# Even mixer: natural token order in hT, and plain fp32 DFT and inverse DFT matmuls in place of three-pass F32R ones

A Trainium2 kernel in Tile, reviewed for correctness before it was run.

## The reference

~~~python
import math
import jax
import jax.numpy as jnp
from jax import lax
import numpy as np
D_MODEL = 1024
BATCH = 1
SEQ = 256
DEPTH = 2
CTX_LEN = 256
GRID_W = 64
N_EVEN = (DEPTH + 1) // 2
N_ODD = DEPTH // 2
ALPHA = (2.0 * DEPTH) ** 0.25
BETA = (8.0 * DEPTH) ** -0.25
N_MOD = 9
D_FF = 2816
LN_EPS = 1e-6
D_FOURIER = D_MODEL // 2
FOURIER_GROUPS = 8
D_HYENA = D_MODEL // 2
HY_ORDER = 2
HY_SHORT = 3
HY_EMB = 33
HY_HID = 64
HY_FAST_DECAY = 0.3
HY_SLOW_DECAY = 1.5
HY_TARGET = 1e-2
EV_IN = D_FOURIER + (HY_ORDER + 1) * D_HYENA
CHUNK = 64
GLA_HEADS = 4
GLA_DK = D_MODEL // 16
GLA_DV = D_MODEL // 8
GLA_RANK = 16
GLA_TAU = 16.0
D_GLA = GLA_HEADS * GLA_DV
HG_HEADS = 4
HG_D = 128
D_HG = HG_HEADS * HG_D
OD_SIZES = (GLA_HEADS * GLA_DK, GLA_HEADS * GLA_DK, D_GLA, D_GLA, GLA_RANK, GLA_RANK,
            D_HG, D_HG, D_HG, D_HG, D_HG)
OD_IN = sum(OD_SIZES)
kernel_name = 'hybrid_fourier_hyena_gla_hgrn2_prefix_dit'
def _split(p, sizes):
    idx = np.cumsum(np.array(sizes))[:-1].tolist()
    return jnp.split(p, idx, axis=-1)
def _ln(x):
    xf = x.astype(jnp.float32)
    mu = jnp.mean(xf, axis=-1, keepdims=True)
    var = jnp.mean(jnp.square(xf - mu), axis=-1, keepdims=True)
    return (xf - mu) * lax.rsqrt(var + LN_EPS)
def _modulate(x, shift, scale):
    return (_ln(x) * (1.0 + scale) + shift).astype(x.dtype)
def _post_ln(x, y, g, b):
    z = ALPHA * x.astype(jnp.float32) + y.astype(jnp.float32)
    return (_ln(z) * g + b).astype(x.dtype)
def _rms_heads(o, g):
    of = o.astype(jnp.float32)
    return of * lax.rsqrt(jnp.mean(jnp.square(of), axis=-1, keepdims=True) + LN_EPS) * g
def _ffn_sublayer(x, shift, scale, gate, w_in, w_out, g, b):
    a, u = jnp.split(_modulate(x, shift, scale) @ w_in, 2, axis=-1)
    y = (jax.nn.silu(a) * u) @ w_out
    return _post_ln(x, 0.5 * gate * y, g, b)
def _fourier_mix(a):
    B, L, C = a.shape
    ag = a.astype(jnp.float32).reshape(B, L, FOURIER_GROUPS, C // FOURIER_GROUPS)
    y = jnp.fft.fft2(ag, axes=(1, 3), norm='ortho').real
    return y.reshape(B, L, C).astype(a.dtype)
def _short_conv(u, w, b):
    up = jnp.pad(u, ((0, 0), (1, 1), (0, 0)))
    return up[:, :-2] * w[0] + up[:, 1:-1] * w[1] + up[:, 2:] * w[2] + b
def _hyena_filters(L, w1, b1, w2, b2, w3, freq):
    f32 = jnp.float32
    t = jnp.linspace(0.0, 1.0, L, dtype=f32)[:, None]
    bands = (HY_EMB - 1) // 2
    fr = jnp.linspace(1e-4, bands - 1, bands, dtype=f32)[None, :]
    idx = jnp.arange(L, dtype=f32)[:, None]
    w = 2.0 * math.pi * idx * fr / L
    z = jnp.concatenate([t, jnp.cos(w), -jnp.sin(w)], axis=-1)
    hdn = jnp.sin(freq * (z @ w1 + b1))
    hdn = jnp.sin(freq * (hdn @ w2 + b2))
    h = (hdn @ w3).astype(f32).reshape(L, 2, HY_ORDER, D_HYENA)
    deltas = jnp.abs(jnp.linspace(math.log(HY_TARGET) / HY_SLOW_DECAY,
                                  math.log(HY_TARGET) / HY_FAST_DECAY, D_HYENA, dtype=f32))
    h = h * jnp.exp(-t * deltas)[:, None, None, :]
    fwd, bwd = h[:, 0], h[:, 1]
    k = jnp.concatenate([fwd, jnp.zeros((1, HY_ORDER, D_HYENA), f32), jnp.flip(bwd[1:], axis=0)], axis=0)
    return k / (jnp.sum(jnp.abs(k), axis=0, keepdims=True) + 1e-6)
def _fft_conv(z, k):
    L = z.shape[1]
    Z = jnp.fft.rfft(z, n=2 * L, axis=1)
    K = jnp.fft.rfft(k, n=2 * L, axis=0)
    return jnp.fft.irfft(Z * K[None], n=2 * L, axis=1)[:, :L]
def _hyena(u, conv_w, conv_b, w1, b1, w2, b2, w3, freq, skip):
    L = u.shape[1]
    u = _short_conv(u, conv_w, conv_b)
    v, x1, x2 = jnp.split(u, 3, axis=-1)
    k = _hyena_filters(L, w1, b1, w2, b2, w3, freq)
    z = v.astype(jnp.float32)
    z = x1 * (_fft_conv(z, k[:, 0]) + z * skip[0])
    z = x2 * (_fft_conv(z, k[:, 1]) + z * skip[1])
    return z.astype(u.dtype)
def _even_mixer(h, w_in, w_out, conv_w, conv_b, w1, b1, w2, b2, w3, freq, skip):
    p = h @ w_in
    a, u = p[..., :D_FOURIER], p[..., D_FOURIER:]
    y = jnp.concatenate([_fourier_mix(a), _hyena(u, conv_w, conv_b, w1, b1, w2, b2, w3, freq, skip)], axis=-1)
    return y @ w_out
def _chunked_gla(q, k, v, g, s0):
    dt = v.dtype
    B, L, H, dk = q.shape
    dv = v.shape[-1]
    n = L // CHUNK
    blk = lambda a: a.astype(jnp.float32).reshape(B, n, CHUNK, H, a.shape[-1])
    q, k, v, g = blk(q), blk(k), blk(v), blk(g)
    G = jnp.cumsum(g, axis=2)
    G_last = G[:, :, -1:]
    q_in = q * jnp.exp(G)
    k_in = k * jnp.exp(-G)
    k_out = k * jnp.exp(G_last - G)
    att = jnp.einsum('bnihd,bnjhd->bnhij', q_in, k_in)
    upto_self = jnp.tril(jnp.ones((CHUNK, CHUNK), dtype=bool))
    att = jnp.where(upto_self, att, 0.0)
    o_intra = jnp.einsum('bnhij,bnjhv->bnihv', att, v)
    def step(S, inp):
        qc, kc, vc, dc = inp
        o = jnp.einsum('bihd,bhdv->bihv', qc, S)
        S = dc[..., None] * S + jnp.einsum('bjhd,bjhv->bhdv', kc, vc)
        return S, o
    xs = (jnp.moveaxis(q_in, 1, 0), jnp.moveaxis(k_out, 1, 0), jnp.moveaxis(v, 1, 0),
          jnp.moveaxis(jnp.exp(G_last[:, :, 0]), 1, 0))
    S, o_inter = lax.scan(step, s0.astype(jnp.float32), xs)
    o = o_intra + jnp.moveaxis(o_inter, 0, 1)
    return o.reshape(B, L, H, dv).astype(dt), S
def _final_state(k, v, g):
    G = jnp.cumsum(g.astype(jnp.float32), axis=1)
    w = jnp.exp(G[:, -1:] - G)
    return jnp.einsum('blhd,blhv->bhdv', k.astype(jnp.float32) * w, v.astype(jnp.float32))
def _flip(a):
    return jnp.flip(a, axis=1)
def _scan_two_way(lat, ctx, need_ctx_out):
    q, kf, gf, kb, gb, v = lat
    cq, ckf, cgf, ckb, cgb, cv = ctx
    B, _, H, dk = kf.shape
    dv = v.shape[-1]
    if need_ctx_out:
        s0 = jnp.zeros((B, H, dk, dv), jnp.float32)
        co_f, sf = _chunked_gla(cq, ckf, cv, cgf, s0)
        co_b, sb = _chunked_gla(_flip(cq), _flip(ckb), _flip(cv), _flip(cgb), s0)
        co = co_f + _flip(co_b)
    else:
        sf = _final_state(ckf, cv, cgf)
        sb = _final_state(_flip(ckb), _flip(cv), _flip(cgb))
        co = None
    o_f, _ = _chunked_gla(q, kf, v, gf, sf)
    o_b, _ = _chunked_gla(_flip(q), _flip(kb), _flip(v), _flip(gb), sb)
    return o_f + _flip(o_b), co
def _odd_mixer(h, hc, w_in, w_out, a_up, a_b, gla_g, lb, hg_g, need_ctx_out):
    B, L, _ = h.shape
    rows = L // GRID_W
    def to_col(a):
        return a.reshape((B, rows, GRID_W) + a.shape[2:]).swapaxes(1, 2).reshape(a.shape)
    def from_col(a):
        return a.reshape((B, GRID_W, rows) + a.shape[2:]).swapaxes(1, 2).reshape(a.shape)
    def features(u):
        lead = u.shape[:2]
        heads = lambda a, H: a.reshape(lead + (H, -1))
        qc, kc, vc, rc, af, ab, qd, ffl, fbl, idd, gd = _split(u @ w_in, OD_SIZES)
        q = heads(qc, GLA_HEADS) * (GLA_DK ** -0.5)
        k = heads(kc, GLA_HEADS)
        v = heads(vc, GLA_HEADS)
        gf = heads(jax.nn.log_sigmoid((af @ a_up[0] + a_b[0]).astype(jnp.float32)) / GLA_TAU, GLA_HEADS)
        gb = heads(jax.nn.log_sigmoid((ab @ a_up[1] + a_b[1]).astype(jnp.float32)) / GLA_TAU, GLA_HEADS)
        ff = lb + (1.0 - lb) * jax.nn.sigmoid(ffl.astype(jnp.float32))
        fb = lb + (1.0 - lb) * jax.nn.sigmoid(fbl.astype(jnp.float32))
        gla = (q, k, gf, k, gb, v)
        hg = (heads(qd, HG_HEADS), heads(1.0 - ff, HG_HEADS), heads(jnp.log(ff), HG_HEADS),
              heads(1.0 - fb, HG_HEADS), heads(jnp.log(fb), HG_HEADS), heads(idd, HG_HEADS))
        return gla, hg, heads(rc, GLA_HEADS), heads(gd, HG_HEADS)
    lat_gla, lat_hg, r, g = features(h)
    ctx_gla, ctx_hg, rc, gc = features(hc)
    o_gla, co_gla = _scan_two_way(lat_gla, ctx_gla, need_ctx_out)
    o_hg, co_hg = _scan_two_way(tuple(to_col(a) for a in lat_hg), ctx_hg, need_ctx_out)
    o_hg = from_col(o_hg)
    def readout(og, oh, r_, g_):
        yg = _rms_heads(og, gla_g) * jax.nn.silu(r_.astype(jnp.float32))
        yh = _rms_heads(oh.astype(jnp.float32) * jax.nn.sigmoid(g_.astype(jnp.float32)), hg_g)
        y = jnp.concatenate([yg.reshape(og.shape[:2] + (D_GLA,)), yh.reshape(oh.shape[:2] + (D_HG,))], axis=-1)
        return y.astype(h.dtype) @ w_out
    y = readout(o_gla, o_hg, r, g)
    yc = readout(co_gla, co_hg, rc, gc) if need_ctx_out else None
    return y, yc
def setup_inputs(seed: int = 0) -> dict:
    key = jax.random.key(seed)
    ks = iter(jax.random.split(key, 28))
    D = D_MODEL
    def nrm(shape, scale):
        return jax.random.normal(next(ks), shape, jnp.float32) * scale
    return {
        'x': nrm((BATCH, SEQ, D), 1.0),
        'c': nrm((BATCH, D), 1.0),
        'ctx': nrm((BATCH, CTX_LEN, D), 1.0),
        'c_ctx': nrm((D,), 1.0),
        'mod_w': nrm((DEPTH, D, N_MOD * D), D ** -0.5),
        'mod_b': nrm((DEPTH, N_MOD * D), 0.02),
        'ffn_w_in': nrm((DEPTH, 2, D, 2 * D_FF), D ** -0.5),
        'ffn_w_out': nrm((DEPTH, 2, D_FF, D), D_FF ** -0.5 * BETA),
        'ln_g': 1.0 + nrm((DEPTH, 3, D), 0.02),
        'ln_b': nrm((DEPTH, 3, D), 0.02),
        'ev_w_in': nrm((N_EVEN, D, EV_IN), D ** -0.5),
        'ev_w_out': nrm((N_EVEN, D_FOURIER + D_HYENA, D), (D_FOURIER + D_HYENA) ** -0.5 * BETA),
        'hy_conv_w': nrm((N_EVEN, HY_SHORT, 3 * D_HYENA), HY_SHORT ** -0.5),
        'hy_conv_b': nrm((N_EVEN, 3 * D_HYENA), 0.02),
        'hy_w1': nrm((N_EVEN, HY_EMB, HY_HID), HY_EMB ** -0.5),
        'hy_b1': nrm((N_EVEN, HY_HID), 0.02),
        'hy_w2': nrm((N_EVEN, HY_HID, HY_HID), HY_HID ** -0.5),
        'hy_b2': nrm((N_EVEN, HY_HID), 0.02),
        'hy_w3': nrm((N_EVEN, HY_HID, 2 * HY_ORDER * D_HYENA), HY_HID ** -0.5),
        'hy_freq': 1.0 + nrm((N_EVEN, HY_HID), 0.02),
        'hy_skip': nrm((N_EVEN, HY_ORDER, D_HYENA), 1.0),
        'od_w_in': nrm((N_ODD, D, OD_IN), D ** -0.5),
        'od_w_out': nrm((N_ODD, D_GLA + D_HG, D), (D_GLA + D_HG) ** -0.5 * BETA),
        'gla_a_up': nrm((N_ODD, 2, GLA_RANK, GLA_HEADS * GLA_DK), GLA_RANK ** -0.5),
        'gla_a_b': nrm((N_ODD, 2, GLA_HEADS * GLA_DK), 0.02),
        'gla_norm_g': 1.0 + nrm((N_ODD, GLA_DV), 0.02),
        'hg_lb': nrm((DEPTH, D_HG), 0.1),
        'hg_norm_g': 1.0 + nrm((N_ODD, HG_D), 0.02),
    }
def reference(x, c, ctx, c_ctx, mod_w, mod_b, ffn_w_in, ffn_w_out, ln_g, ln_b,
              ev_w_in, ev_w_out, hy_conv_w, hy_conv_b, hy_w1, hy_b1, hy_w2, hy_b2, hy_w3, hy_freq, hy_skip,
              od_w_in, od_w_out, gla_a_up, gla_a_b, gla_norm_g, hg_lb, hg_norm_g):
    B = x.shape[0]
    sm = jax.nn.softmax(hg_lb.astype(jnp.float32), axis=0)
    lower_bounds = jnp.cumsum(sm, axis=0) - sm[0]
    xc = ctx
    for i in range(DEPTH):
        last = i == DEPTH - 1
        odd = i % 2 == 1
        ctx_used = odd or not last
        j = i // 2
        m = (jax.nn.silu(c) @ mod_w[i] + mod_b[i]).reshape(B, N_MOD, 1, D_MODEL)
        mc = (jax.nn.silu(c_ctx) @ mod_w[i] + mod_b[i]).reshape(N_MOD, D_MODEL)
        x = _ffn_sublayer(x, m[:, 0], m[:, 1], m[:, 2], ffn_w_in[i, 0], ffn_w_out[i, 0], ln_g[i, 0], ln_b[i, 0])
        if ctx_used:
            xc = _ffn_sublayer(xc, mc[0], mc[1], mc[2], ffn_w_in[i, 0], ffn_w_out[i, 0], ln_g[i, 0], ln_b[i, 0])
        h = _modulate(x, m[:, 3], m[:, 4])
        if odd:
            hc = _modulate(xc, mc[3], mc[4])
            y, yc = _odd_mixer(h, hc, od_w_in[j], od_w_out[j], gla_a_up[j], gla_a_b[j], gla_norm_g[j],
                               lower_bounds[i], hg_norm_g[j], not last)
        else:
            ev = (ev_w_in[j], ev_w_out[j], hy_conv_w[j], hy_conv_b[j], hy_w1[j], hy_b1[j],
                  hy_w2[j], hy_b2[j], hy_w3[j], hy_freq[j], hy_skip[j])
            y = _even_mixer(h, *ev)
            yc = _even_mixer(_modulate(xc, mc[3], mc[4]), *ev) if not last else None
        x = _post_ln(x, m[:, 5] * y, ln_g[i, 1], ln_b[i, 1])
        x = _ffn_sublayer(x, m[:, 6], m[:, 7], m[:, 8], ffn_w_in[i, 1], ffn_w_out[i, 1], ln_g[i, 2], ln_b[i, 2])
        if not last:
            xc = _post_ln(xc, mc[5] * yc, ln_g[i, 1], ln_b[i, 1])
            xc = _ffn_sublayer(xc, mc[6], mc[7], mc[8], ffn_w_in[i, 1], ffn_w_out[i, 1], ln_g[i, 2], ln_b[i, 2])
    return x
_drawn_inputs = setup_inputs
def setup_inputs(seed=0):
    import zlib
    import numpy as np
    out = dict(_drawn_inputs(seed))
    spreads = {}
    factors = {'ctx': 2.955,
     'hy_conv_b': 6.292,
     'hy_b1': 8.0,
     'hy_b2': 8.0,
     'hy_freq': 8.0,
     'gla_a_b': 8.0,
     'gla_norm_g': 8.0,
     'hg_lb': 5.137,
     'hg_norm_g': 8.0}
    for name, (base, spread) in spreads.items():
        noise = np.random.default_rng([zlib.crc32(name.encode()), seed]).standard_normal(out[name].shape)
        drawn = base * np.exp(spread * noise) if base else spread * noise
        out[name] = jnp.asarray(drawn.astype(out[name].dtype))
    for name, factor in factors.items():
        out[name] = (out[name] * factor).astype(out[name].dtype)
    return out
~~~

## The kernel before

This version passed the check below.

Parts that the change does not touch are left out, as marked.

~~~python
from contextlib import ExitStack
import numpy as np
import concourse.bass as bass
import concourse.tile as tile
from concourse import mybir
from concourse._compat import with_exitstack
F32 = mybir.dt.float32
F32R = mybir.dt.float32r
BF16 = mybir.dt.bfloat16
I32 = mybir.dt.int32
AF = mybir.ActivationFunctionType
ALU = mybir.AluOpType
PSUM = bass.MemoryType.PSUM
DRAM = bass.MemoryType.DRAM
P = 128
D = 1024
KD = D // P
L = 256
NT = 4
T = 512
FF = 2816
KF = FF // P
ALPHA = 4.0 ** 0.25
EPS = 1e-6
MAGIC = 12582912.0
TWO_PI = 2.0 * np.pi
# ... lines 27 to 29 left out
PI_F = float(np.nextafter(np.float32(np.pi), np.float32(0)))
GATE_ROW = {(0, 2): 0, (0, 5): 1, (0, 8): 2, (1, 2): 3, (1, 5): 4, (1, 8): 5}
COL_OF = {0: 0, 1: 1, 3: 2, 4: 3, 6: 4, 7: 5}
class Stream:
    def __init__(self, nc, pool, tag, bufs, spare, ahead_load, ahead_split):
# ... lines 35 to 38 left out
        self.ahead_load, self.ahead_split = ahead_load, ahead_split
    def add(self, src, split=True, spare=False, pool=False):
        self.units.append((src, split, spare, pool))
    def load_to(self, i):
        while self.n_load <= min(i, len(self.units) - 1):
# ... lines 44 to 47 left out
            else:
                w = self.pool.tile([P, 1024], F32, tag=self.tag, name=f"{self.tag}{j}", bufs=self.bufs)
# ... lines 50 to 52 left out
    def split_to(self, i):
        while self.n_split <= min(i, len(self.units) - 1):
# ... lines 55 to 57 left out
            if split:
# ... lines 59 to 61 left out
                else:
                    hi = self.pool.tile([P, 1024], F32R, tag="whi", name=f"whi{j}")
                    lo = self.pool.tile([P, 1024], F32R, tag="wlo", name=f"wlo{j}")
# ... lines 65 to 78 left out
G = {}
SEEN = {}
# ... lines 81 to 87 left out
FL = Flags()
ORDER = """
X M M h R h X M F F M M h M m M p0 M h R p0 M p0 X h W h p1 m p1 p0 f p1 X f f F m M m f M M f m M p1 M M f p0 p1 m m w m m f m R m m t00 w f R t00 F x x p2 p3 t10 t10 c f x p2 p3 x m p2 p2 m f m p3 t20 m m p2 f t20 f f x m p3 M w c x m m f t30 t30 f w m f f m m p3 m t01 t01 x x t31 t11 t21 x t11 t21 x t31 w x x d0 d0 f x x d2 R f x d1 d2 d2 R w x d1 d0 d3 d1
"""
EVEN = """
# ... lines 93 to 96 left out
def kernel_body(ctx: ExitStack, tc: tile.TileContext, a, out, stop=None):
    nc = tc.nc
    pe, act, dve, gp, sy = nc.tensor, nc.scalar, nc.vector, nc.gpsimd, nc.sync
    cp = ctx.enter_context(tc.tile_pool(name="cp", bufs=1))
    wp = ctx.enter_context(tc.tile_pool(name="wp", bufs=3))
    sp = ctx.enter_context(tc.tile_pool(name="sp", bufs=31))
    hp = ctx.enter_context(tc.tile_pool(name="hp", bufs=1))
    tp = ctx.enter_context(tc.tile_pool(name="tp", bufs=4))
    ps = ctx.enter_context(tc.tile_pool(name="ps", bufs=8, space=PSUM))
    dp = ctx.enter_context(tc.tile_pool(name="dp", bufs=1, space=DRAM))
    ctx.enter_context(tc.manual_schedule())
    count = [0]
    def S(shape, dt=F32, name="s"):
        count[0] += 1
        return sp.tile(shape, dt, tag="s", name=f"{name}{count[0]}")
    def H(shape, dt=F32, name="h"):
        count[0] += 1
        return tp.tile(shape, dt, tag="h", name=f"{name}{count[0]}", bufs=5)
    def Q(shape, name="q", dt=F32):
        count[0] += 1
        return tp.tile(shape, dt, tag="q", name=f"{name}{count[0]}", bufs=24)
    def PS(name="ps"):
        count[0] += 1
        return ps.tile([P, 512], F32, tag="ps", name=f"{name}{count[0]}")
# ... lines 121 to 163 left out
    ident = cp.tile([P, P], F32, name="ident")
    sel = cp.tile([P, 2, 4], F32, name="sel")
    modb = cp.tile([P, 2, 9, 2, 8], F32, name="modb")
    ones = cp.tile([P, P], F32, name="ones")
    mhalf = cp.tile([P, 1], F32, name="mhalf")
    modc = cp.tile([P, 2, 6, 2, 8], F32, name="modc")
    cst = cp.tile([P, 8, 32], F32, name="cst")
    cc = cp.tile([P, 8, 2], F32, name="cc")
    gate_d = dp.tile([6, 2, D], F32, name="gate_d")
    kf_d = dp.tile([2, 2, P, 2, 512], F32, name="kf_d")
    def split(dst_hi, dst_lo, src, lo_eng=None):
        act.copy(dst_hi, src)
        (lo_eng or dve).tensor_tensor(dst_lo, src, dst_hi.bitcast(F32), op=ALU.subtract)
    def rpow(dst, var, eps, scale=1.0):
        n = var.shape[-1]
        t = Q([P, n], name="rp")
# ... lines 180 to 219 left out
    X = {}
# ... lines 221 to 253 left out
    def post_ln(t, y, gate, g, b, ax, eps, fine=False):
# ... lines 255 to 269 left out
        if not v1:
# ... lines 271 to 275 left out
            x1 = S([P, D], name="x")
            dve.scalar_tensor_tensor(z, z, mv[:, 0:1], g, op0=ALU.subtract, op1=ALU.mult)
            yield
            if v2:
# ... lines 280 to 296 left out
        elif key[0] == "z":
            act.activation(x1, x1, AF.Copy, scale=rstd)
            gp.tensor_tensor(x1, x1, b, op=ALU.add)
        else:
            dve.scalar_tensor_tensor(x1, x1, rstd, b, op0=ALU.mult, op1=ALU.add)
# ... lines 302 to 327 left out
    def new_hT():
        t = hp.tile([P, KD, 2, T], F32R, tag="hT", name=f"hT{count[0]}")
        for k in range(KD):
            hT[k] = t[:, k]
        hT["all"] = t
    def transposed(g, xn):
        pt = PS("ptr")
        for i in range(4):
            pe.transpose(pt[:, P * i:P * i + P], xn[:, P * (4 * g + i):P * (4 * g + i) + P], ident)
        return pt
    def to_hT(t, g, xn, l, m, pt=None, eng=None):
        s = t // 2
        if pt is None:
            pt = transposed(g, xn)
            yield
        odd = (t + g) % 2
        if not eng:
            eng = g_(f"{key[0]}e{t}{g}", odd), g_(f"{key[0]}l{t}{g}", odd)
        hm = H([P, 4, P], name="hm")
        for i in range(4):
            k = 4 * g + i
            sc, sh = modc[:, l, COL_OF[m + 1], s, k:k + 1], modc[:, l, COL_OF[m], s, k:k + 1]
            if eng[0]:
                dve.tensor_scalar(hm[:, i], pt[:, P * i:P * i + P], sc, sh, op0=ALU.mult, op1=ALU.add)
            else:
                act.activation(hm[:, i], pt[:, P * i:P * i + P], AF.Identity, bias=sh, scale=sc)
        yield
        dst = hT["all"][:, 4 * g:4 * g + 4, :, P * t:P * t + P]
        if (l, m) == (0, 3):
            dst = dst.rearrange("p k c (e i) -> p k c e i", e=2)
            hm = hm.rearrange("p k (i e) -> p k e i", e=2)
        split(dst[:, :, 0], dst[:, :, 1], hm, gp if eng[1] else dve)
        yield
    pend = {}
    def close(t, y, gate, g, b, ax, eps, nxt, late=False, fine=False):
        yield from post_ln(t, y, gate, g, b, ax, eps, fine)
        if nxt is None:
            return
        xn = {}
        yield from norm(t, xn)
        if "all" not in hT:
            new_hT()
        tr = zipped(to_hT(t, 0, xn[t], *nxt), to_hT(t, 1, xn[t], *nxt))
        if late:
            pend[t] = tr
        else:
            yield from tr
    def due(t):
        if t in pend:
            run(pend.pop(t))
    def mm3(o, wh, wl, xh, xl, start, stop):
        pe.matmul(o, lhsT=wh, rhs=xh, start=start, stop=False)
        pe.matmul(o, lhsT=wh, rhs=xl, start=False, stop=False)
        pe.matmul(o, lhsT=wl, rhs=xh, start=False, stop=stop)
    def fm_unit(o, view=lambda x: x):
        hi, lo = ws.get()
        for k in range(KD):
            mm3(o, hi[:, P * k:P * k + P], lo[:, P * k:P * k + P], view(hT[k][:, 0, :]), view(hT[k][:, 1, :]), k == 0, k == KD - 1)
    def tok_mm(y, w, lhs, k, t, nk):
        hh, hl = lhs(k, t)
        for h in range(2):
            c = slice(512 * h, 512 * h + 512)
            mm3(y[h], hh, hl, w[0][:, c], w[1][:, c], k == 0, k == nk - 1)
    def tok_out(lhs, nk, tiles, fill=None, tail=0, done=None, cuts=None, hmajor=False):
        cols = {t: [slice(0, 512), slice(512, 1024)] for t in tiles}
# ... lines 393 to 395 left out
        def mm(t, w, k, i):
            hh, hl = lhs(k, t)
            c = cols[t][i]
            mm3(y[t][i], hh, hl, w[0][:, c], w[1][:, c], k == 0, k == nk - 1)
        for k in range(nk - tail):
            w = ws.get()
# ... lines 402 to 423 left out
    def tm_mm(y, w, kp, t):
        for kk in range(2):
            k = 2 * kp + kk
            c = slice(512 * kk, 512 * kk + 512)
            x = hT[k][:, :, P * t:P * t + P]
            mm3(y, x[:, 0], x[:, 1], w[0][:, c], w[1][:, c], k == 0, k == KD - 1)
    def tm_head(tiles, done, n=1):
        w = {}
# ... lines 432 to 461 left out
    def warm(n):
        wm = PS("wm")
        for _ in range(n):
            pe.matmul(wm[:, 0:P], lhsT=ones, rhs=ones, start=True, stop=True)
    def to_features(dst, pairs, h):
        yield
        pt = PS("pt")
        for f in range(2 * len(pairs)):
            pe.transpose(pt[:, P * f:P * f + P], h[:, P * f:P * f + P], ident)
        yield
        for n, b in enumerate(pairs):
            split(b[:, :, 0, dst], b[:, :, 1, dst], pt[:, 256 * n:256 * n + 256].rearrange("p (k t) -> p k t", k=2))
        yield
    TAIL = 6
    def queue_ffn(l, i):
        for kp in range(4):
            ws.add(a["ffn_head"][l, i, kp], True, True, FL.get(f"w{kp}", kp == 3) if l + i == 0 else g_(f"q{l}{i}h{kp}", kp % 2))
        for f in range(2, KF):
            for au in range(2):
                ws.add(a["ffn_in"][l, i, f, au], True, False, au == 1)
        for s in range(2):
            for k in range(KF):
                ws.add(a["ffn_out"][l, i, P * k:P * k + P, :], True, s == 1 and KF - TAIL <= k < KF - 1, g_(f"q{l}{i}o{k}", int(k % 2 == 1 and k < KF - 3)) if s and k > 11 else k % 2)
    def ffn(l, i, extra=(), head=None):
        hs = [{0: S([P, 2, 2, L], F32R, name="hh")} for s in range(2)]
        def done(t, y):
# ... lines 488 to 490 left out
            return to_features(slice(P * (t % 2), P * (t % 2) + P), [hs[t // 2][0]], h)
        todo = (head or tm_head)(range(NT), done)
        bg.extend(extra)
        for f in range(2, KF):
# ... lines 495 to 497 left out
            if f == 5 and stop == "head":
                return hs
            pa, pu = PS("pa"), PS("pu")
            fm_unit(pa)
            if todo:
                run(todo)
                todo = None
            step(1)
            fm_unit(pu)
            step(1 + f % 2)
            sa = H([P, T], name="sa")
            act.activation(sa, pa, AF.Silu)
            dve.tensor_tensor(sa, sa, pu, op=ALU.mult)
            for s in range(2):
                h = hs[s][f // 2][:, f % 2]
                split(h[:, 0], h[:, 1], sa[:, L * s:L * s + L], gp)
        return hs
    def ffn_close(l, i, hs, nxt):
# ... lines 516 to 531 left out
        flush()
        hT.clear()
        k0 = key[0] = f"c{l}{i}"
        bg.append(alternate(closing(0, y[0]), closing(1, y[1])))
        def done(t, y):
# ... lines 537 to 539 left out
            if t == 3:
                flush()
            bg.append(closing(t, y, True))
            now.append(t)
        def fill(k):
            if now:
                step(g_(f"{k0}s3", 1))
            elif k >= KF - TAIL:
                step(g_(f"{k0}s2", 1))
            else:
                if k % 2:
                    hs[1].pop(k // 2)
                if k >= KF - TAIL - 3:
                    ws.split_spare(ws.pos + g_(f"{k0}b{KF - TAIL - k}", 1))
                step(g_(f"{k0}s1", 2) if k > g_(f"{k0}s0", 2) else 1)
        now = []
        tok_out(lhs, KF, (2, 3), fill, TAIL, done)
    cw = cp.tile([P, 12, 4], F32, name="cw")
    def load_consts(src, name):
        _, m, _, n = src.shape
        r = S([P, m, 2, n], name="raw")
        sy.dma_start(out=r, in_=src)
        yield
        t = S([P, m, 2, 2, n], F32R, name=name)
        split(t[:, :, 0], t[:, :, 1], r, gp)
        yield t
    def sin_layer(dst, pin, bias, freq):
        v = H([dst.shape[0], L], name="sv")
        dve.tensor_scalar(v, pin, bias, freq, op0=ALU.add, op1=ALU.mult)
        n = H([dst.shape[0], L], name="sn")
        yield
        dve.tensor_scalar(n, v, 1.0 / TWO_PI, MAGIC, op0=ALU.mult, op1=ALU.add)
        dve.tensor_scalar_add(n, n, -MAGIC)
        yield
        for c in (PI2_HI, PI2_MID, PI2_LO):
            dve.scalar_tensor_tensor(v, n, -c, v, op0=ALU.mult, op1=ALU.add)
        dve.tensor_scalar(v, v, PI_F, -PI_F, op0=ALU.min, op1=ALU.max)
        act.activation(dst, v, AF.Sin)
        yield
    def filter_operands():
        misc = S([P, 1024], name="misc")
        zt, w1, w2, hc = misc[0:33, 0:L], misc[0:33, 256:320], misc[0:64, 320:448], misc[:, 448:451]
        hd = misc[:, 512:1024].rearrange("p (i t) -> p i t", i=2)
# ... lines 583 to 588 left out
        yield win
        dft = S([P, 2, 2, P], name="dft")
        sy.dma_start(out=dft, in_=a["dft"])
        yield dft
        sy.dma_start(out=w3[:, 1], in_=a["hy_w3"][:, 1])
        skip = S([P, 2, 512], name="skip")
# ... lines 595 to 597 left out
    def filter_hidden(zt, w1, w2, hd, hc):
        for i, w, x, n in ((0, w1, zt, 64), (1, w2, hd[0:64, 0], P)):
            p1 = PS("p1")
            pe.matmul(p1[0:n, 0:L], lhsT=w, rhs=x, start=True, stop=True)
            yield from sin_layer(hd[0:n, i], p1[0:n, 0:L], hc[0:n, i:i + 1], hc[0:n, 2:3])
    def spectrum(o, hd, w3, win, cs, skip, T=None):
        early, T = T is not None, T or S
        sd, ab, s2 = [], [], []
        def lin(tt):
            pf = [PS("pf") for _ in range(2)]
            for dr in range(2):
                r = slice(64 * dr, 64 * dr + 64)
                pe.matmul(pf[dr], lhsT=hd[r, 1, tt:L:2], rhs=w3[r, o], start=True, stop=True)
            return pf
        def norm1():
            pn = PS("pn")
            for n in range(4):
                for j in range(4):
                    pe.matmul(pn[32 * j:32 * j + 32, 0:P], lhsT=ones[:, 0:32], rhs=ab[n // 2][:, n % 2, P * j:P * j + P],
                              start=n == 0, stop=n == 3, tile_position=(0, 32 * j))
            ab.clear()
            return pn
        def product(c, e):
            pk = PS("pk")
            mm3(pk, cs[:, c, 0, e], cs[:, c, 1, e], sd[e][0][:, c], sd[e][1][:, c], True, True)
            return pk
        def scale():
            pr = PS("pr")
            for j in range(4):
                pe.matmul(pr[:, P * j:P * j + P], lhsT=eb[:, j], rhs=rc, start=True, stop=True)
            rs = H([P, 512], name="rs")
            act.copy(rs, pr)
            return rs
        lins = [lin(0)]
# ... lines 632 to 635 left out
        for tt in range(2):
# ... lines 637 to 642 left out
            if tt == 0:
                gp.memset(fb[0:1, 1], 0.0)
            yield
            s2.append(T([P, 2, 512], name="s2"))
            ab.append(T([P, 2, 512], name="ab"))
            (gp if not early or FL.get(f"s2{tt}", 1) else dve).tensor_tensor(s2[tt][:, 1], fb[:, 0], fb[:, 1], op=ALU.subtract)
            dve.tensor_tensor(s2[tt][:, 0], fb[:, 0], fb[:, 1], op=ALU.add)
            if early and FL.get(f"ab{tt}", 1):
# ... lines 651 to 658 left out
            for c in range(2):
                split(sd[tt][0][:, c], sd[tt][1][:, c], s2[tt][:, c], (gp if FL.get(f"fl{tt}{c}", c) else dve) if early else (gp if c else dve))
            yield
        if not early:
# ... lines 663 to 669 left out
        for j in range(4):
            dve.tensor_scalar_mul(eb[:, j], ones, ident[:, 32 * j:32 * j + 1])
        yield
        todo = [(c, e) for c in range(2) for e in range(2)]
# ... lines 674 to 683 left out
        for c, e in todo:
            pk = pks.pop((c, e), None) or product(c, e)
            if e == 0:
                kk = T([P, 2, 512], name="kk")
                dve.tensor_tensor(kk[:, 0], pk, rs, op=ALU.mult)
                if c == 0:
                    gp.tensor_tensor(kk[:, 0], kk[:, 0], skip()[:, o], op=ALU.add)
            else:
                dve.tensor_tensor(kk[:, 1], pk, rs, op=ALU.mult)
# ... lines 693 to 697 left out
    def combine(o, c, kk):
        d = H([P, 512], name="kd")
        gp.tensor_tensor(d, *((kk[:, 1], kk[:, 0]) if c else (kk[:, 0], kk[:, 1])), op=ALU.subtract)
        sy.dma_start(out=kf_d[o, c, :, 1], in_=d)
        yield
        gp.tensor_tensor(kk[:, 0], kk[:, 0], kk[:, 1], op=ALU.add)
        sy.dma_start(out=kf_d[o, c, :, 0], in_=kk[:, 0])
        yield
# ... lines 706 to 712 left out
    def queue_even():
        for kp in range(4):
            ws.add(a["ev_tm"][kp], True, True, g_(f"qeh{kp}", kp % 2))
        for f in range(12):
            ws.add(a["ev_in"][f], True, False, g_(f"qei{f}", 0))
        for k in range(KD):
            ws.add(a["ev_out"][P * k:P * k + P, :], True, k < 5, g_(f"qeo{k}", 0))
    def even_mixer():
        consts = {n: load_consts(a[n], n) for n in ("four_t", "four_f", "dft", "idft")}
        for c in consts.values():
            next(c)
        at = {}
        def done_a(t, y):
            at[t] = S([P, 2, 512], F32R, name="at")
            split(at[t][:, 0], at[t][:, 1], y)
        tm_head(range(NT), done_a)
        def conv(g):
            for i in range(4):
                if i % 2 == 0:
                    pair = S([P, 2, T], name="cv")
                pu = PS("pu")
                fm_unit(pu.rearrange("p (e t i) -> p e t i", e=2, t=NT),
                        lambda x: x.rearrange("p (t e i) -> p e t i", e=2, t=NT))
                pv = pu.rearrange("p (e s i) -> p e s i", e=2, s=2)
                w = cw[:, 4 * g + i, :]
                u = pair[:, i % 2].rearrange("p (e s i) -> p e s i", e=2, s=2)
                act.activation(u, pv, AF.Identity, bias=w[:, 3:4], scale=w[:, 1:2])
                for d, o, c in ((u[:, 0], pv[:, 1], 2), (u[:, 1], pv[:, 0], 0),
                                (u[:, 0, :, 1:], pv[:, 1, :, :-1], 0), (u[:, 1, :, :-1], pv[:, 0, :, 1:], 2)):
                    dve.scalar_tensor_tensor(d, o, w[:, c:c + 1], d, op0=ALU.mult, op1=ALU.add)
                cv[g].append(pair[:, i % 2])
                yield
        cv = [[], [], []]
        z, z2, kf, ys = {}, {}, {}, {}
        xg = [{}, {}]
        def tok_major(g):
            for t in range(NT):
                pt = PS("pt")
                c = 2 * (t % 2) + t // 2
                for f in range(4):
                    pe.transpose(pt[:, P * f:P * f + P], cv[g][f][:, P * c:P * c + P], ident)
                if g == 0:
                    z[t] = S([P, 2, 512], F32R, name="z")
                    split(z[t][:, 0], z[t][:, 1], pt)
                else:
                    x = xg[g - 1]
                    if t % 2 == 0:
                        x[t // 2] = S([P, 2, 512], name="xg")
                    if g_(f"ex{g}{t}", 0):
                        dve.tensor_copy(x[t // 2][:, t % 2], pt)
                    else:
                        act.copy(x[t // 2][:, t % 2], pt)
                if t == NT - 1:
                    cv[g].clear()
                yield
        def load_k(o):
            for c in range(2):
                t = S([P, 2, 512], name="kf")
                sy.dma_start(out=t, in_=kf_d[o, c])
                kf[o, c] = t
            yield
        def forward(o, s):
            zc = []
            for c in range(2):
                pz = [PS("pz"), PS("pz")]
                for e in range(2):
                    zz = z[2 * s + e]
                    mm3(pz[e], con["dft"][:, c, 0, e], con["dft"][:, c, 1, e], zz[:, 0], zz[:, 1], True, True)
                yield
                t = S([P, 2, 512], name="zc")
                act.copy(t[:, 0], pz[0])
                yield
                p, q = pz[1], t[:, 0]
                dve.tensor_tensor(t[:, 1], *((p, q) if c else (q, p)), op=ALU.subtract)
                dve.tensor_tensor(q, q, p, op=ALU.add)
                zc.append(t)
                yield
            zc, zs = zc
            kr, ki = kf[o, 0], kf[o, 1]
            y0, t1 = S([P, 2, 512], name="y0"), S([P, 2, 512], name="t1")
            dve.tensor_tensor(y0, zc, kr, op=ALU.mult)
            yield
            dve.tensor_tensor(t1, zs, ki, op=ALU.mult)
            (gp if g_(f"ey{o}{s}0", 1) else dve).tensor_tensor(y0, y0, t1, op=ALU.subtract)
            yield
            dve.tensor_tensor(zc, zc, ki, op=ALU.mult)
            yield
            dve.tensor_tensor(zs, zs, kr, op=ALU.mult)
            (gp if g_(f"ey{o}{s}1", 1) else dve).tensor_tensor(zc, zc, zs, op=ALU.add)
            yield
            ys[o, s] = []
            for n, (yy, op) in enumerate(((y0, ALU.add), (zc, ALU.subtract), (y0, ALU.subtract), (zc, ALU.add))):
                r = H([P, 512], name="yp")
                (gp if g_(f"ec{o}{s}{n}", 1) else dve).tensor_tensor(r, yy[:, 0], yy[:, 1], op=op)
                yield
                y = S([P, 2, 512], F32R, name="yf")
                split(y[:, 0], y[:, 1], r, gp if g_(f"es{o}{s}{n}", 0) else dve)
                ys[o, s].append(y)
                yield
        def inverse(o, s):
            for e in range(2):
                po = PS("po")
                for c in range(2):
                    y, m = ys[o, s][2 * e + c], con["idft"]
                    mm3(po, m[:, c, 0, e], m[:, c, 1, e], y[:, 0], y[:, 1], c == 0, c == 1)
                yield
                x = xg[o][s][:, e]
                if o:
                    if e == 0:
                        z2[s] = S([P, 2, 512], name="z2")
                    dve.tensor_tensor(z2[s][:, e], po, x, op=ALU.mult)
                else:
                    r = H([P, 512], name="r")
                    dve.tensor_tensor(r, po, x, op=ALU.mult)
                    yield
                    t = 2 * s + e
                    z[t] = S([P, 2, 512], F32R, name="z")
                    split(z[t][:, 0], z[t][:, 1], r, gp if g_(f"ez{t}", 0) else dve)
                if e:
                    ys.pop((o, s))
                yield
        pq, yr = {}, []
        def over_tokens(s):
            for f in range(4):
                if f not in pq:
                    pq[f] = S([P, 2, 2, L], F32R, name="pq")
                pp = PS("pp")[:, 0:L]
                for tt in range(2):
                    w, m = at[2 * s + tt][:, :, P * f:P * f + P], con["four_t"]
                    mm3(pp, w[:, 0], w[:, 1], m[:, 0, 0, tt], m[:, 0, 1, tt], tt == 0, tt == 1)
                split(pq[f][:, 0, s], pq[f][:, 1, s], pp)
                if f == 3:
                    at.pop(2 * s), at.pop(2 * s + 1)
                yield
        def over_channels():
            M = 129
            for f in range(4):
                if f % 2 == 0:
                    yr.append(S([P, 2, T], name="yr"))
                pa = PS("py")[:, 0:2 * M + 2].rearrange("p (s t) -> p s t", s=2)
                pb = PS("py")[:, 0:2 * P].rearrange("p (s t) -> p s t", s=2)
                q, m = pq.pop(f), con["four_f"]
                mm3(pa, m[:, 0, 0, 0], m[:, 0, 1, 0], q[:, 0, :, 0:M + 1], q[:, 1, :, 0:M + 1], True, True)
                mm3(pb, m[:, 0, 0, 1], m[:, 0, 1, 1], q[:, 0, :, P:], q[:, 1, :, P:], True, True)
                yield
                y = yr[f // 2][:, f % 2].rearrange("p (s t) -> p s t", s=2)
                act.copy(y[:, :, 0:M], pa[:, :, 0:M])
                dve.tensor_tensor(y[:, :, :128:-1], y[:, :, 1:128], pb[:, :, 1:], op=ALU.subtract)
                dve.tensor_tensor(y[:, :, 1:128], y[:, :, 1:128], pb[:, :, 1:], op=ALU.add)
                yield
        def fourier():
            for f in range(4):
                split(hT[f][:, 0], hT[f][:, 1], yr[f // 2][:, f % 2], gp if g_(f"fp{f}", 1) else dve)
                yield
        def to_yt(s):
            for g in range(2):
                pt = PS("pt")
                for f in range(2):
                    for e in range(2):
                        pe.transpose(pt[:, 256 * f + P * e:256 * f + P * e + P],
                                     z2[s][:, e, P * (2 * g + f):P * (2 * g + f) + P], ident)
                yield
                y = hT["all"][:, 4 + 2 * g:6 + 2 * g, :, L * s:L * s + L]
                y = y.rearrange("p k c (i e) -> p k c e i", e=2)
                split(y[:, :, 0], y[:, :, 1], pt.rearrange("p (f e i) -> p f e i", f=2, e=2))
                yield
        def renew():
            hT.clear()
            new_hT()
            yield
        gens = {"A": conv(0), "B": conv(1), "C": conv(2), "v": tok_major(0), "x": tok_major(1), "u": tok_major(2),
# ... lines 884 to 888 left out
        for i, (n, g) in enumerate(consts.items()):
            def const(n=n, g=g):
                con[n] = next(g)
                yield
            gens[f"q{i}"] = const()
        con = {}
        def go(order):
            for n in order:
                next(gens[n], None)
                yield
        before, after = EVEN.split("|")
        run(go(before.split()))
        return go(after.split())
    lbc = cp.tile([P, 4, 2], F32, name="lbc")
    lbb = cp.tile([P, 2, 4], F32, name="lbb")
    def lower_bound():
# ... lines 905 to 908 left out
        for i in range(2):
            dve.tensor_tensor(e[:, i], b[:, i], mx, op=ALU.subtract)
        act.activation(e, e, AF.Exp)
        sm = Q([P, 4], name="sm")
# ... lines 913 to 917 left out
        dve.tensor_tensor(lb, e[:, 0], e[:, 1], op=ALU.add)
        dve.tensor_tensor(lb, lb, e[:, 0], op=ALU.subtract)
        dve.tensor_scalar(lbc[:, :, 1], lb, -0.5, 0.5, op0=ALU.mult, op1=ALU.add)
        dve.tensor_tensor(lbc[:, :, 0], lb, lbc[:, :, 1], op=ALU.add)
        yield
    def queue_odd():
        for f in range(17):
            ws.add(a["od_fm"][f], True, f < g_("SPN", 4), g_(f"qoi{f}", int(f in (1, 3, 4) or f > 5 and f % 2 == 1)))
        for n in range(4):
            for kp in range(4):
                ws.add(a["od_tm"][n, kp], True, n == 3, g_(f"qot{n}{kp}", kp % 2))
        for k in range(KD):
            ws.add(a["od_out"][P * k:P * k + P, :], True, k < 5, g_(f"qoo{k}", int(k < 5)))
    def odd_mixer():
        ab_c = Q([P, 2, 2], name="abc")
# ... lines 933 to 946 left out
        F = [[None] * 3, [None] * 3]
        K = [[None] * 3, [None] * 3]
        G = [[None] * 3, [None] * 3]
        q = [None] * 3
        V = [{}, {}]
        def fm_lat(n):
            o = PS("ql")[:, 0:L]
            hi, lo = ws.get()
            for k in range(KD):
                x = hT[k][:, :, 0:L]
                mm3(o, hi[:, P * k:P * k + P], lo[:, P * k:P * k + P], x[:, 0], x[:, 1], k == 0, k == KD - 1)
            step(n)
            return o
        qs = S([P, 4, L], name="qh")
        for i in range(4):
            o = fm_lat(g_(f"o{i}", 2))
            act.copy(scan_view(qs[:, i]), raster(o))
            if i == g_("od2", 0):
                due(2)
# ... lines 966 to 982 left out
        E, U = [], []
# ... lines 984 to 1054 left out
        QK, XX, KC, DT, ST = {}, {}, {}, {}, {}
# ... lines 1056 to 1175 left out
        def tm_group(tiles, n):
# ... lines 1177 to 1182 left out
            return y
        def permute(dst, src):
            for r in range(4):
                for w in range(2):
# ... lines 1187 to 1197 left out
        OG = S([P, 2, 512], name="OG")
        OH = S([P, 2, 512], name="OH")
# ... lines 1200 to 1286 left out
    def ffn_lat(l, i):
        hs = {}
        def chunk():
# ... lines 1290 to 1295 left out
            return y
        def gated(c, t, pa, pu, n):
            if t == 0:
                for f in range(0, n, 2):
# ... lines 1300 to 1447 left out
    def W(shape, name):
        count[0] += 1
        tag = {"fb": "whi", "s2": "wlo", "ab": "wlo", "kk": "whi"}[name]
        return wp.tile(shape, F32, tag=tag, name=f"{name}{count[0]}")
# ... lines 1452 to 1501 left out
    def head(tiles, done):
# ... lines 1503 to 1519 left out
        return gens["d3"]
    if stop == "hT":
        flush()
        for t in range(NT):
            due(t)
        return dump_hT()
    hs = ffn(0, 0, [zipped(chain(spectrum(1, hd, con["w3"], con["win"], cs, lambda: con["skip"]), combine_first()), mods([(0, m) for m in range(2, 8)]))], head)
    if stop == "head":
        return
# ... lines 1529 to 1558 left out
def lay_out(inputs):
# ... lines 1560 to 1562 left out
    o["x"] = np.concatenate([i["x"][0], i["ctx"][0]], 0)
    o["c_cols"] = np.stack([i["c"][0], i["c_ctx"]], -1).reshape(8, P, 2).transpose(1, 0, 2)
    o["mod_w0"] = i["mod_w"][0][:, 0:2 * D]
    o["mod_w"] = i["mod_w"].reshape(2, D, 9, KD, P).transpose(0, 2, 3, 4, 1)
    o["c_rows"] = np.stack([i["c"][0], i["c_ctx"]])
    o["mod_bias"] = np.broadcast_to(i["mod_b"].reshape(2, 9, 1, 8, P), (2, 9, 2, 8, P)).transpose(4, 0, 1, 2, 3)
    sel = np.zeros((P, 2, 4), f32)
    for j in range(4):
        for n in range(2):
            sel[32 * j + n, n, j] = 1
    o["sel"] = sel
    o["ident"] = np.eye(P, dtype=f32)
    o["ln_g"], o["ln_b"] = i["ln_g"], i["ln_b"]
    o["ffn_in"] = i["ffn_w_in"].reshape(2, 2, KD, P, 2, KF, P).transpose(0, 1, 5, 4, 3, 2, 6).reshape(2, 2, KF, 2, P, 1024)
    o["ffn_out"] = i["ffn_w_out"]
    pairs = lambda w: w.reshape(4, 2, P, 512).transpose(0, 2, 1, 3).reshape(4, P, 1024)
    o["ev_tm"] = pairs(i["ev_w_in"][0][:, :512])
    o["ev_in"] = i["ev_w_in"][0][:, 512:].reshape(KD, P, 12, P).transpose(2, 1, 0, 3).reshape(12, P, 1024)
    o["ev_out"] = i["ev_w_out"][0]
    o["hy_conv"] = np.concatenate([i["hy_conv_w"][0], i["hy_conv_b"]], 0).reshape(4, 12, P).transpose(2, 1, 0)
    t = np.linspace(0.0, 1.0, L, dtype=f32)[:, None]
    fr = np.linspace(1e-4, 15, 16, dtype=f32)[None]
    idx = np.arange(L, dtype=f32)[:, None]
    w = (f32(TWO_PI) * idx * fr / f32(L)).astype(f32)
    small = np.zeros((P, 451), f32)
    small[0:33, 0:256] = np.concatenate([t, np.cos(w), -np.sin(w)], -1).astype(f32).T
    small[0:33, 256:320] = i["hy_w1"][0]
    small[0:64, 320:384] = small[0:64, 384:448] = i["hy_w2"][0]
    for n, c in enumerate(("hy_b1", "hy_b2", "hy_freq")):
        small[0:64, 448 + n] = small[64:, 448 + n] = i[c][0]
    o["hy_small"] = small
    o["hy_w3"] = i["hy_w3"][0].reshape(64, 2, 2, 512).transpose(1, 0, 2, 3).reshape(P, 2, 512)
    deltas = np.abs(np.linspace(np.log(1e-2) / 1.5, np.log(1e-2) / 0.3, 512, dtype=f32))
    o["hy_win"] = np.exp(-t * deltas[None]).astype(f32).reshape(P, 2, 512)
    o["hy_skip"] = i["hy_skip"][0]
    th = np.pi * (np.arange(P)[None] + 0.5) / L * np.arange(L)[:, None]
    cs = np.stack([np.cos(th), np.sin(th)]).reshape(2, P, 2, P)
    o["dft"] = cs.transpose(1, 0, 2, 3).astype(f32)
    o["idft"] = (cs.transpose(3, 0, 2, 1) / L).astype(f32)
    ang = TWO_PI * np.outer(np.arange(64), np.arange(64)) / 64
    four = np.zeros((P, 2, P))
    for g in range(2):
        c = slice(64 * g, 64 * g + 64)
        four[c, 0, c], four[c, 1, c] = np.cos(ang), -np.sin(ang)
    o["four_f"] = four.astype(f32)[:, None]
    ang = TWO_PI * np.outer(np.arange(L), np.arange(L)) / L
    m = np.concatenate([np.cos(ang)[:, 0:129], np.sin(ang)[:, 1:128]], 1) / 128
    m = m.astype(f32).reshape(2, 64, 2, L).transpose(0, 2, 1, 3)
    o["four_t"] = m.reshape(2, P, L).transpose(1, 0, 2)[:, None]
    od = i["od_w_in"][0]
    cols = [1568 + P * n for n in range(4)] + [0, P] + [1536] + [2080 + P * n for n in range(8)] + [256, 384]
    o["od_fm"] = np.stack([od[:, c:c + P].reshape(KD, P, P).transpose(1, 0, 2).reshape(P, 1024) for c in cols])
    o["od_tm"] = np.stack([pairs(od[:, c:c + 512]) for c in (3104, 512, 3616, 1024)])
    o["od_out"] = np.concatenate([i["od_w_out"][0][512:], i["od_w_out"][0][:512]])
    w = i["ffn_w_in"]
    o["ffn_head"] = np.stack([[pairs(np.concatenate([w[l, n, :, 0:256], w[l, n, :, FF:FF + 256]], 1)) for n in range(2)] for l in range(2)])
    w = w[1, 1]
    parts = []
    for c in range(5):
        parts += [w[:, 512 * c:512 * c + 512], w[:, FF + 512 * c:FF + 512 * c + 512]]
    parts.append(np.concatenate([w[:, 2560:FF], w[:, FF + 2560:]], 1))
    o["ffn_tm"] = np.stack([pairs(m) for m in parts])
    up = np.zeros((32, 2, 256), f32)
    up[0:16, 0], up[16:32, 1] = i["gla_a_up"][0]
    o["gla_up"] = up
    o["gla_a_b"] = i["gla_a_b"][0].reshape(2, 2, P).transpose(2, 0, 1)
    o["gla_norm_g"], o["hg_norm_g"] = i["gla_norm_g"], i["hg_norm_g"]
    o["hg_lb"] = i["hg_lb"].reshape(2, 4, P).transpose(2, 0, 1)
    reset = np.ones((2, 2, T), f32)
    reset[0][:, [0, 64, 128, 192, 256]] = 0
    reset[1][:, [63, 127, 191, 255, 511]] = 0
    o["scan_reset"] = reset.reshape(2, 2 * T)
    jj, ii = np.arange(P)[:, None], np.arange(P)[None]
    o["masks"] = np.stack([jj <= ii, jj >= ii], 1).astype(np.int32)
    return {k: np.ascontiguousarray(v) for k, v in o.items()}
def build(nc, arrays, out_shape, stop=None):
    aps = {n: nc.dram_tensor(f"in_{n}_dram", v.shape, mybir.dt.from_np(v.dtype), kind="ExternalInput").ap()
           for n, v in arrays.items()}
    out = nc.dram_tensor("out_0_dram", out_shape, F32, kind="ExternalOutput").ap()
# ... lines 1642 to 1652 left out
~~~

## The change

The even mixer no longer stores its modulated activations with even and odd tokens separated inside each tile. `hT` keeps natural token order, so the short convolution becomes two shifted multiply-adds, and the even/odd separation the DFT needs comes from step-2 slices in `tok_major`. The Hyena DFT and inverse DFT run as single fp32 matmuls on unsplit operands, which removes the hi/lo splits of `z`, `ys`, `dft` and `idft`. The Fourier token table is laid out in natural order to match, and the elementwise work moves from GpSimd to VectorE.

~~~diff
--- before.py
+++ after.py
@@ -352,11 +352,8 @@
             else:
                 act.activation(hm[:, i], pt[:, P * i:P * i + P], AF.Identity, bias=sh, scale=sc)
         yield
         dst = hT["all"][:, 4 * g:4 * g + 4, :, P * t:P * t + P]
-        if (l, m) == (0, 3):
-            dst = dst.rearrange("p k c (e i) -> p k c e i", e=2)
-            hm = hm.rearrange("p k (i e) -> p k e i", e=2)
         split(dst[:, :, 0], dst[:, :, 1], hm, gp if eng[1] else dve)
         yield
     pend = {}
     def close(t, y, gate, g, b, ax, eps, nxt, late=False, fine=False):
@@ -559,10 +556,13 @@
         _, m, _, n = src.shape
         r = S([P, m, 2, n], name="raw")
         sy.dma_start(out=r, in_=src)
         yield
+        if name[0] != "f":
+            yield r
+            return
         t = S([P, m, 2, 2, n], F32R, name=name)
-        split(t[:, :, 0], t[:, :, 1], r, gp)
+        split(t[:, :, 0], t[:, :, 1], r)
         yield t
     def sin_layer(dst, pin, bias, freq):
         v = H([dst.shape[0], L], name="sv")
         dve.tensor_scalar(v, pin, bias, freq, op0=ALU.add, op1=ALU.mult)
@@ -730,31 +730,30 @@
             for i in range(4):
                 if i % 2 == 0:
                     pair = S([P, 2, T], name="cv")
                 pu = PS("pu")
-                fm_unit(pu.rearrange("p (e t i) -> p e t i", e=2, t=NT),
-                        lambda x: x.rearrange("p (t e i) -> p e t i", e=2, t=NT))
-                pv = pu.rearrange("p (e s i) -> p e s i", e=2, s=2)
+                fm_unit(pu)
+                pv = pu.rearrange("p (s t) -> p s t", s=2)
                 w = cw[:, 4 * g + i, :]
-                u = pair[:, i % 2].rearrange("p (e s i) -> p e s i", e=2, s=2)
+                u = pair[:, i % 2].rearrange("p (s t) -> p s t", s=2)
                 act.activation(u, pv, AF.Identity, bias=w[:, 3:4], scale=w[:, 1:2])
-                for d, o, c in ((u[:, 0], pv[:, 1], 2), (u[:, 1], pv[:, 0], 0),
-                                (u[:, 0, :, 1:], pv[:, 1, :, :-1], 0), (u[:, 1, :, :-1], pv[:, 0, :, 1:], 2)):
-                    dve.scalar_tensor_tensor(d, o, w[:, c:c + 1], d, op0=ALU.mult, op1=ALU.add)
+                dve.scalar_tensor_tensor(u[:, :, :-1], pv[:, :, 1:], w[:, 2:3], u[:, :, :-1], op0=ALU.mult, op1=ALU.add)
+                dve.scalar_tensor_tensor(u[:, :, 1:], pv[:, :, :-1], w[:, 0:1], u[:, :, 1:], op0=ALU.mult, op1=ALU.add)
                 cv[g].append(pair[:, i % 2])
                 yield
         cv = [[], [], []]
         z, z2, kf, ys = {}, {}, {}, {}
         xg = [{}, {}]
         def tok_major(g):
             for t in range(NT):
                 pt = PS("pt")
-                c = 2 * (t % 2) + t // 2
+                c = L * (t // 2) + t % 2
                 for f in range(4):
-                    pe.transpose(pt[:, P * f:P * f + P], cv[g][f][:, P * c:P * c + P], ident)
+                    pe.transpose(pt[:, P * f:P * f + P], cv[g][f][:, c:c + L - 1:2], ident)
                 if g == 0:
-                    z[t] = S([P, 2, 512], F32R, name="z")
-                    split(z[t][:, 0], z[t][:, 1], pt)
+                    if t % 2 == 0:
+                        z[t // 2] = S([P, 2, 512], name="z")
+                    act.copy(z[t // 2][:, t % 2], pt)
                 else:
                     x = xg[g - 1]
                     if t % 2 == 0:
                         x[t // 2] = S([P, 2, 512], name="xg")
@@ -775,10 +774,9 @@
             zc = []
             for c in range(2):
                 pz = [PS("pz"), PS("pz")]
                 for e in range(2):
-                    zz = z[2 * s + e]
-                    mm3(pz[e], con["dft"][:, c, 0, e], con["dft"][:, c, 1, e], zz[:, 0], zz[:, 1], True, True)
+                    pe.matmul(pz[e], lhsT=con["dft"][:, c, e], rhs=z[s][:, e], start=True, stop=True)
                 yield
                 t = S([P, 2, 512], name="zc")
                 act.copy(t[:, 0], pz[0])
                 yield
@@ -792,43 +790,36 @@
             y0, t1 = S([P, 2, 512], name="y0"), S([P, 2, 512], name="t1")
             dve.tensor_tensor(y0, zc, kr, op=ALU.mult)
             yield
             dve.tensor_tensor(t1, zs, ki, op=ALU.mult)
-            (gp if g_(f"ey{o}{s}0", 1) else dve).tensor_tensor(y0, y0, t1, op=ALU.subtract)
+            dve.tensor_tensor(y0, y0, t1, op=ALU.subtract)
             yield
             dve.tensor_tensor(zc, zc, ki, op=ALU.mult)
             yield
             dve.tensor_tensor(zs, zs, kr, op=ALU.mult)
-            (gp if g_(f"ey{o}{s}1", 1) else dve).tensor_tensor(zc, zc, zs, op=ALU.add)
+            dve.tensor_tensor(zc, zc, zs, op=ALU.add)
             yield
             ys[o, s] = []
             for n, (yy, op) in enumerate(((y0, ALU.add), (zc, ALU.subtract), (y0, ALU.subtract), (zc, ALU.add))):
-                r = H([P, 512], name="yp")
-                (gp if g_(f"ec{o}{s}{n}", 1) else dve).tensor_tensor(r, yy[:, 0], yy[:, 1], op=op)
-                yield
-                y = S([P, 2, 512], F32R, name="yf")
-                split(y[:, 0], y[:, 1], r, gp if g_(f"es{o}{s}{n}", 0) else dve)
-                ys[o, s].append(y)
+                if n % 2 == 0:
+                    ys[o, s].append(S([P, 2, 512], name="yf"))
+                dve.tensor_tensor(ys[o, s][n // 2][:, n % 2], yy[:, 0], yy[:, 1], op=op)
                 yield
         def inverse(o, s):
             for e in range(2):
                 po = PS("po")
                 for c in range(2):
-                    y, m = ys[o, s][2 * e + c], con["idft"]
-                    mm3(po, m[:, c, 0, e], m[:, c, 1, e], y[:, 0], y[:, 1], c == 0, c == 1)
+                    pe.matmul(po, lhsT=con["idft"][:, c, e], rhs=ys[o, s][e][:, c], start=c == 0, stop=c == 1)
                 yield
                 x = xg[o][s][:, e]
                 if o:
                     if e == 0:
                         z2[s] = S([P, 2, 512], name="z2")
                     dve.tensor_tensor(z2[s][:, e], po, x, op=ALU.mult)
                 else:
-                    r = H([P, 512], name="r")
-                    dve.tensor_tensor(r, po, x, op=ALU.mult)
-                    yield
-                    t = 2 * s + e
-                    z[t] = S([P, 2, 512], F32R, name="z")
-                    split(z[t][:, 0], z[t][:, 1], r, gp if g_(f"ez{t}", 0) else dve)
+                    if e == 0:
+                        z[s] = S([P, 2, 512], name="z")
+                    dve.tensor_tensor(z[s][:, e], po, x, op=ALU.mult)
                 if e:
                     ys.pop((o, s))
                 yield
         pq, yr = {}, []
@@ -861,9 +852,9 @@
                 dve.tensor_tensor(y[:, :, 1:128], y[:, :, 1:128], pb[:, :, 1:], op=ALU.add)
                 yield
         def fourier():
             for f in range(4):
-                split(hT[f][:, 0], hT[f][:, 1], yr[f // 2][:, f % 2], gp if g_(f"fp{f}", 1) else dve)
+                split(hT[f][:, 0], hT[f][:, 1], yr[f // 2][:, f % 2])
                 yield
         def to_yt(s):
             for g in range(2):
                 pt = PS("pt")
@@ -1606,10 +1597,9 @@
         four[c, 0, c], four[c, 1, c] = np.cos(ang), -np.sin(ang)
     o["four_f"] = four.astype(f32)[:, None]
     ang = TWO_PI * np.outer(np.arange(L), np.arange(L)) / L
     m = np.concatenate([np.cos(ang)[:, 0:129], np.sin(ang)[:, 1:128]], 1) / 128
-    m = m.astype(f32).reshape(2, 64, 2, L).transpose(0, 2, 1, 3)
-    o["four_t"] = m.reshape(2, P, L).transpose(1, 0, 2)[:, None]
+    o["four_t"] = m.astype(f32).reshape(2, P, L).transpose(1, 0, 2)[:, None]
     od = i["od_w_in"][0]
     cols = [1568 + P * n for n in range(4)] + [0, P] + [1536] + [2080 + P * n for n in range(8)] + [256, 384]
     o["od_fm"] = np.stack([od[:, c:c + P].reshape(KD, P, P).transpose(1, 0, 2).reshape(P, 1024) for c in cols])
     o["od_tm"] = np.stack([pairs(od[:, c:c + 512]) for c in (3104, 512, 3616, 1024)])
~~~

## The check

The check is the build for the chip, then a run in the instruction-level simulator with its race detector on. The run must end, and the outputs must be finite and agree with the reference within bounds. The ways it can end:

A. it passes
B. a data race: two accesses to the same memory (SBUF, PSUM or DRAM) that nothing orders, a PSUM bank conflict among them
C. a semaphore race: a wait that different increments can meet, or an increment or clear that is not ordered with a wait and can change what the wait sees
D. deadlock or hang: instructions wait on each other for ever, whether the build finds the cycle, the simulator stops, or the run times out
E. NaN or inf turns up in an output or on the way
F. wrong values: finite, but they differ from the reference by more than the check allows
G. a read of memory that was never written or still holds another tile's data, or an access out of bounds
H. the build refuses the kernel: no space, an operand or instruction that the hardware rules do not allow, or a check of the builder such as low-precision accumulation
I. the chip stops the program with an error

## The review, before the run

**Token order (highest risk, since every consumer must agree).** `to_hT` now writes natural order for (0,3).
- `at` comes from `tm_head` on natural tiles. `four_t` is now `reshape(2, P, L).transpose(1, 0, 2)`, so row p of half tt is token 128·tt+p. This matches `m[:, 0, 0, tt]` paired with `at[2 * s + tt]`.
- `tok_major` reads `c = L * (t // 2) + t % 2` with slice `c:c + L - 1:2`. That spans 255 columns at step 2, giving 128 elements. The largest case is t=3: c=257, stop 512, last element 511, so it stays in bounds.
- Partition i therefore holds token 2i+e of sequence s. This is what `dft` (`cs` reshaped `(2, P, 2, P)`) expects, and the old block offset `P * c` selected the same tokens.
- A stepped fp32 PE operand already exists in `lin`: `hd[r, 1, tt:L:2]`.
- `to_yt` still writes parity e into `(i e)`, and `z2[s][:, e]` is still parity e. `fourier` writes frequency order, which the input order does not affect.

**Convolution.** With `(s t)` views, `u[:, :, :-1] += pv[:, :, 1:]*w2` and `u[:, :, 1:] += pv[:, :, :-1]*w0` give w0·u[t-1]+w1·u[t]+w2·u[t+1]+b. No term crosses the sequence boundary. Each op has one PSUM tensor input, and its in-place operand has the same pattern as its output.

**Constants.** `name[0] != "f"` returns raw fp32 tiles for `dft` and `idft` only. Their shape is [P,2,2,128], and `con["dft"][:, c, e]` is [128,128]. `four_t` and `four_f` are still split to F32R for `mm3`. The spectrum's `cs` operand has its own `dft` load in `filter_operands`.

**Generator steps against the unchanged `EVEN` string (least trusted place, since the string is not shown).** `forward` loses four steps and `inverse(0, s)` loses two. Surplus tokens are harmless because of `next(gens[n], None)`.
- Fewer steps make producers finish earlier. After four calls in the `n` loop the old code had appended `ys` 0 and 1; the new code has all four halves. An `inverse` that was legal before therefore still finds its operands.
- `ys[o, s][e][:, c]` is written at n=2e+c, the same mapping as the old `ys[2 * e + c]`.
- The consumers that move earlier are the e=1 matmul in `inverse(0, s)` (call 4 to 3) and its multiply by `xg[0][s][:, 1]` (call 5 to 4). The first is covered above. The second breaks only if the last needed `tok_major(1)` step sits between those two calls, which is improbable.
- A chained generator in the hidden `gens` lines could also shift. The names and the separate `(o, s)` arguments suggest individual entries.

**Slots.** The "s" tag has 31 slots of 4 KB.
- `z` drops from four tiles to two, and each `ys` entry from four to two.
- `dft` and `idft` need only the raw tile.
- `ys` tiles are first written one call earlier than before, but the savings cover that almost everywhere.
- The "h" tag (5 slots) loses the `yp` and `r` tiles. PSUM tile counts are unchanged: `pz` takes two per c and `po` one per e.

**Lifetimes.** `z[s]` is rebound in `inverse(0, s)` only after `forward(0, s)` has read it, and `forward(1, s)` needs both halves, which now complete at call 4. Tile's automatic dependencies order the PE, ACT, DVE and DMA accesses, since no manual semaphores are involved. PSUM bank accesses are serialised the same way.

**Matmul rules.** Both operands are fp32, with 512 output columns in one bank. The forward uses start and stop on every matmul. The inverse uses `start=c == 0, stop=c == 1` on one `po` with nothing else in that bank. The kernel already runs plain fp32 matmuls of this width in `lin`.

**Numerics.** Full fp32 replaces a hi/lo split that dropped the lo·lo term, so accuracy should not worsen.

**Uninitialised reads.** Both halves of `z[s]`, `ys` tiles and `xg` are written before use, subject to the `EVEN` point above.

Chances: A 0.88, B 0.01, C 0.005, D 0.03, E 0.005, F 0.03, G 0.015, H 0.02, I 0.005.

Forecast: A

## The result

The version passed the check. It also gave the right result on a Trainium2 chip.

## Which parts matter

Each of these was run through the same check:

- the change without its part at lines 356 to 564 (from `if (l, m) == (0, 3):`) of the kernel before: was refused by the build ("AssertionError: matmul output partition dimension mismatch: expected 256 (lhsT free dimension), but got 128 /   line 891, in even_mixer: run(go(before.split())) /   line 137, in run: for _ in g:")
- the change without its part at lines 779 to 796 (from `zz = z[2 * s + e]`) of the kernel before: was refused by the build ("AssertionError: matmul output partition dimension mismatch: expected 1 (lhsT free dimension), but got 128 /   line 137, in run: for _ in g: /   line 889, in go: next(gens[n], None)")
- the change without its part at lines 816 to 830 (from `y, m = ys[o, s][2 * e + c], con["idft"]`) of the kernel before: was refused by the build ("AssertionError: matmul output partition dimension mismatch: expected 1 (lhsT free dimension), but got 128 /   line 137, in run: for _ in g: /   line 892, in go: next(gens[n], None)")

## Why

**Constants and their indexing.** This is the only coupling that the runs with a part left out reach. `load_consts` now yields the raw `[P, m, 2, n]` tile for `dft` and `idft`, and `con["dft"][:, c, e]` and `con["idft"][:, c, e]` then give 128 columns.

- With lines 356 to 564 kept as before, the tile is the split `[P, m, 2, 2, n]`. The new index `[:, c, e]` then covers 2 × 128 = 256 columns, and the build says "expected 256 (lhsT free dimension), but got 128".
- With the old matmul code kept in `forward` or in `inverse`, `[:, c, 0, e]` on the raw tile picks one element per partition. The build says "expected 1 (lhsT free dimension), but got 128" in each case.

All three are refusals over shape, so none of them tests the token order or the numbers. The first also left out the removal of the `(l, m) == (0, 3)` branch, but it stopped before that could show.

**Token order.** Three places must agree with natural order in `hT`.

- `at` holds token 128·tt + p. The new `four_t`, `reshape(2, P, L).transpose(1, 0, 2)`, puts that token in row p of half tt. The old table put token 128·tt + 2i + e in row 64·e + i. Keeping it would build and should give finite wrong values (not run).
- `cv[g][f][:, c:c + L - 1:2]` with `c = L * (t // 2) + t % 2` covers 128 tokens of one parity and one sequence. At t = 3 it starts at 257 and ends at 511. The old block `P * c` would hand the DFT tokens in the wrong order (not run).
- `fm_unit(pu)` leaves PSUM as `(s t)`, the view that the convolution uses.

**Convolution.** `u[:, :, :-1]` takes `pv[:, :, 1:]` with `w[:, 2:3]`, and `u[:, :, 1:]` takes `pv[:, :, :-1]` with `w[:, 0:1]`. Because `s` is its own dimension, token 255 of one sequence never meets token 0 of the other. A flat slice over 512 columns would mix them at that seam (not run). Each op reads one tensor from PSUM, the limit that the Trainium skill sets under "PSUM — Partial Sum Buffer".

**Accumulation.** The forward matmul is complete in itself, with `start=True, stop=True`. The inverse uses `start=c == 0, stop=c == 1` on a `po` of its own. `start=True` on both would lose the first product (not run).

**Halves of `ys` and `z`.** `ys[o, s][n // 2][:, n % 2]` with n = 2e + c matches `ys[o, s][e][:, c]`, and `z[s][:, e]` matches its writers. `z[s]` is rebound in `inverse(0, s)`, after `forward(0, s)` has used the old tile.

**Generator steps.** `forward` has four fewer yields and `inverse(0, s)` has two fewer, against an unchanged `EVEN`. Surplus names are absorbed by `next(gens[n], None)`. Producers of `ys` only finish earlier. The multiply by `xg[0][s][:, 1]` moves from call 5 to call 4 of `inverse(0, s)`. The pass shows that its operand is ready by then.

**Slots.** `z` takes two tiles where it took four, and `ys` takes two per `(o, s)` where it took four. `yp` and `r` leave the five "h" slots.

**Not settled.** No run isolates the `four_t` layout, the stepped slice, the convolution or the move from GpSimd to VectorE. How much margin the numbers had is not shown.

## On a chip

The change puts dependent VectorE ops back to back, such as `dve.tensor_tensor(t1, zs, ki, op=ALU.mult)` followed by `dve.tensor_tensor(y0, y0, t1, op=ALU.subtract)`. The Trainium skill, under "VectorE: DVE Perf Modes", measures stale reads on trn2 in some dependent pairs that have no semaphore between them (a `[P,1]` statistic read as a scalar operand, and the tail of a tile just written); the pair here is not of that kind, since Tile's automatic dependencies order it. This version also gave the right result on a Trainium2 chip, which is evidence that no such stale read spoiled that run and not a proof for the pattern.

## The review in hindsight

The forecast of A was right. The deciding step was to follow the token order through all its consumers: the `four_t` rows against `at`, and the slice `c:c + L - 1:2` against the rows of `dft`. The bounds were worked out for the largest t.

The constants check was also the right one. The review gave the raw shape as [P,2,2,128] and `con["dft"][:, c, e]` as [128,128]. The refusals at 256 and at 1 show that this shape and this index have to change together.

The weakest step was the schedule. The review counted the lost yields correctly and showed that `ys` is complete in time, but it could only call a late `xg[0][s][:, 1]` "improbable". The `EVEN` string is among the lines left out above, so the visible code could not close that point. The review named it as its least trusted place.

One argument was thin. "Full fp32 replaces a hi/lo split that dropped the lo·lo term, so accuracy should not worsen" is reasoning about which products are kept and carries no worked error figure. The outcome agrees with it but does not measure it.

## What to carry to other kernels

When a change drops a permuted layout, list every consumer of that order, host tables included, and work out one index in each. When a constant loses a dimension such as hi/lo, change the producer and every index in the same step. Here each half-done version that was run was refused over the lhsT width, but a wrong order of the same shape would not be caught that way. When generators driven by a fixed order string lose yields, count which operations move earlier and check that each operand is already written by then.
